# A change to a kernel

A Trainium2 kernel in raw Bass. Each change is traced through the code before it is run; then its result is given, and at the end why.

## The inputs

From the reference program:

~~~python
D_MODEL = 1024
BATCH = 1
SEQ = 256
DEPTH = 2
N_META = 16
BLOCK = 128
PAD = BLOCK - N_META
MLA_HEADS = 8
MLA_NOPE = 64
MLA_ROPE = 32
MLA_QK = MLA_NOPE + MLA_ROPE
MLA_V = 64
Q_LORA = 384
KV_LORA = 256
ROPE_BASE = 10000.0
FOX_HEADS = 8
FOX_DIM = 64
CONV_WIDTH = 3
D_FF = 4 * D_MODEL
EPS = 1e-6
NEG = -1e30
N_EVEN = (DEPTH + 1) // 2
N_ODD = DEPTH // 2
ATTN_SPLITS = (Q_LORA, KV_LORA, MLA_ROPE, FOX_HEADS * FOX_DIM, FOX_HEADS * FOX_DIM, FOX_HEADS * FOX_DIM, FOX_HEADS)
ATTN_IN = Q_LORA + KV_LORA + MLA_ROPE + 3 * FOX_HEADS * FOX_DIM + FOX_HEADS
MIX_OUT = MLA_HEADS * MLA_V + FOX_HEADS * FOX_DIM
N_MIXERS = 2
N_ATTN_LAYERS = (DEPTH + 1) // 2
N_MLSTM_LAYERS = DEPTH // 2
DA_HEADS = 8
DA_HEAD_DIM = 64
DA_V_DIM = 2 * DA_HEAD_DIM
DA_PROJ = 3 * DA_HEADS * 2 * DA_HEAD_DIM
Q_BLOCK = 128
REL_BUCKETS = 32
REL_MAX_DIST = 128
ML_HEADS = 4
ML_V_DIM = D_MODEL // ML_HEADS
ML_QK_DIM = ML_V_DIM // 2
ML_CHUNK = 64
CONV_WIDTH_2 = 4
D_FF_2 = 4 * D_MODEL
def setup_inputs(seed=0):
    out = dict(first_inputs(seed))
    for name, value in second_inputs(seed + 1).items():
        if name != "x":
            out[name + "_2"] = value
    return out
def setup_inputs(seed=0):
    import zlib
    import numpy as np
    out = dict(_drawn_inputs(seed))
    spreads = {}
    factors = {'g_mix': 3.331,
     'g_mlp': 3.057,
     'g_cq': 8.0,
     'g_ckv': 8.0,
     'g_q_mla': 8.0,
     'g_k_mla': 8.0,
     'g_q_fox': 8.0,
     'g_k_fox': 8.0,
     'b_forget': 64.0,
     'attn_lambda_q1_2': 200.0,
     'attn_lambda_k1_2': 3.395,
     'attn_lambda_q2_2': 23.208,
     'mlstm_norm_2': 13.216,
     'mlstm_b_i_2': 200.0,
     'mlstm_conv_b_2': 200.0,
     'mlstm_head_norm_2': 128.321,
     'rel_bias_2': 4.664,
     'attn_norm_2': 8.0,
     'attn_lambda_k2_2': 8.0,
     'attn_subln_2': 8.0,
     'mlp_norm_2': 8.0,
     'mlstm_conv_w_2': 4.613}
    for name, (base, spread) in spreads.items():
        noise = np.random.default_rng([zlib.crc32(name.encode()), seed]).standard_normal(out[name].shape)
        drawn = base * np.exp(spread * noise) if base else spread * noise
        out[name] = __import__('jax').numpy.asarray(drawn.astype(out[name].dtype))
    for name, factor in factors.items():
        out[name] = (out[name] * factor).astype(out[name].dtype)
    return out
~~~

## The kernel

This version passes the check below. Parts that the changes do not touch are left out, as marked.

~~~python
from contextlib import ExitStack
import concourse.bass as bass
from concourse import mybir
F32 = mybir.dt.float32
F32R = mybir.dt.float32r
ALU = mybir.AluOpType
ACT = mybir.ActivationFunctionType
P = 128
D = 1024
KB = D // P
N_META, SEQ = 16, 256
T = N_META + SEQ
# ... lines 13 to 19 left out
TQ = 96
NT = 3
HEADS = 8
NOPE, ROPE, QK, DV = 64, 32, 96, 64
Q_LORA, KV_LORA = 384, 256
CQB, CKVB = Q_LORA // P, KV_LORA // P
FOX = 64
# ... lines 27 to 29 left out
S = SEQ
TS = S // P
# ... lines 32 to 36 left out
RAW = 4
RING = 4
PSR = 4
MISC = 4
# ... lines 41 to 74 left out
def plan():
    blocks, groups, base = [], 0, {}
    def add(stage, kind, count, per_group):
        nonlocal groups
        base[stage] = (len(blocks), groups)
        for n in range(count):
            blocks.append((kind, groups + n // per_group, n % per_group))
        groups += -(-count // per_group)
    add("a_in", "std", 4, 2)
    add("a_flog", "flog", 1, 1)
    add("a_rest", "std", 14, 2)
# ... lines 86 to 90 left out
    add("up0", "std", FB, 2)
    add("dn0", "std", FB, 2)
    add("c_in", "std", 3 * KB, 2)
# ... lines 94 to 103 stand in the diff
    add("m_in", "std", 4, 2)
    add("m_gate", "gate", 1, 1)
    add("m_rest", "std", 20, 2)
    add("m_out", "std", KB, 2)
    add("up3", "std", FB, 2)
    add("dn3", "std", FB, 2)
    return blocks, base
# ... lines 111 to 121 left out
def build(nc, d, out):
    blocks, base = plan()
    n_blocks = len(blocks)
    B = {k: v[0] for k, v in base.items()}
    G = {k: v[1] for k, v in base.items()}
# ... lines 127 to 129 left out
    counts = [("a_in", 19), ("a_uk", 16), ("a_of", 8), ("a_om", 8), ("up0", 32), ("dn0", 8), ("c_in", 24),
              ("c_out", 8), ("up1", 32), ("dn1", 8), ("d_in", 24), ("d_out", 8), ("up2", 32), ("dn2", 8),
# ... lines 132 to 140 left out
            ("b", row_b["attn_norm_2"]), ("b", row_b["mlp_norm_2"]), ("b", row_b["mlstm_norm_2"]),
            ("b", row_b["mlp_norm_2"] + 8), ("b", row_b["final_norm_2"])]
    MLP = [HALOED, LAST, LAST, LAST]
# ... lines 144 to 150 stand in the diff
            return ctx.enter_context(nc.semaphore(name))
        PS = ctx.enter_context(nc.psum_tensor("PS", [P, 8, 512], F32))
        raw = [sb(f"raw{i}", [P, 2 * D]) for i in range(RAW)]
# ... lines 154 to 158 left out
        ident, ones = sb("ident", [P, P]), sb("ones", [P, P])
# ... lines 160 to 166 left out
        lam = sb("lam", [P, 12])
# ... lines 168 to 173 left out
        with ExitStack() as s:
# ... lines 175 to 177 left out
            lam_in, lam_tmp = sb("lam_in", [P, 4, DV], F32, s), sb("lam_tmp", [P, 2, DV], F32, s)
        with ExitStack() as s:
# ... lines 180 to 184 left out
            vtok, otok = sb("vtok", [TQ, NT, 2 * HEADS * DV], F32, s), sb("otok", [TQ, 2, NT, P], F32, s)
# ... lines 186 to 192 left out
        with ExitStack() as s:
            cg, gg = sb("cg", [P, KB, T - HALO], F32, s), sb("gg", [P, KB, T - HALO], F32, s)
            cy, cs = sb("cy", [P, KB, S], F32, s), sb("cs", [P, 2, S], F32, s)
# ... lines 196 to 206 stand in the diff
        with ExitStack() as s:
            mz = sb("mz", [P, 3 * KB * S], F32, s)
            mqk, mt1 = sb("mqk", [P, KB * S], F32, s), sb("mt1", [P, KB * S], F32, s)
# ... lines 210 to 218 left out
        names = """w_hi w_lo w_used psum_read const_in vec_in x_in lam_in_s rel_in rel_out mask_in rel_spread bias_in sel_in
# ... lines 220 to 224 left out
            d_rt d_rtok d_zero d_hi d_lo d_s d_max d_exp d_ratio d_first d_prob d_t d_pt d_o d_osq d_ss d_ln d_rs d_res lam_dot lam_exp lam_done
            ms_done mg_zero m_scaled mq_first mq_conv mq_conv_odd mq_odd_step mq_log mq_arg mq_exp mq_done ms_log ms_arg m_vt m_vtok mg_abs mg_ln mg_rows mg_t mg_u
            m_bc m_arg m_w m_causal m_s m_pr m_nd m_em m_abs m_dmax m_rden m_hn m_hsq m_ss m_ln m_rs m_out""".split()
        Z = {n: sem(n) for n in names}
        w_hi, w_lo, w_used, psum_read = Z["w_hi"], Z["w_lo"], Z["w_used"], Z["psum_read"]
        block = ctx.enter_context(nc.Block())
        def std(ap):
# ... lines 232 to 246 left out
        def part_view(buf, b):
            kind = blocks[b][0]
            r = buf[b % RING]
            if kind == "std":
                return std(r[:, :])
            if kind == "flog":
                return std(r[:, :])[:, :, 0:HEADS]
            if kind == "gate":
                return std(r[:, :])[:, :, 0:64].rearrange("p k (a c) -> p k a c", a=2)[:, :, :, 0:ML_HEADS]
# ... lines 256 to 261 left out
        def at(buf, n, tok):
            if isinstance(buf, tuple):
# ... lines 264 to 270 left out
            return hid2[:, n * 2 * count:(n + 1) * 2 * count].rearrange("p (a t) -> p a t", a=2)
        def d_map(buf, n, m):
# ... lines 273 to 278 stand in the diff
            which, col = GAIN[n]
            return (vec_a if which == "a" else vec_b)[:, bass.ds(k + col, 1)]
# ... lines 281 to 284 left out
        def f32(ap):
            return ap.bitcast(F32)
        def kpn(w):
            return w.rearrange("(k p) n -> p k n", p=P)
        def bank(stage, o):
            if stage == "d_in":
# ... lines 291 to 295 left out
        N_D = HEADS * TS
# ... lines 297 to 305 left out
        QK_LOG = (2, 4, 8, 10, 13, 14, 16, 17)
# ... lines 307 to 311 left out
        D_AT = (12, 16, 19, 22)
        G_AT = (15, 19)
# ... lines 314 to 318 left out
        LATENT = {13: 4, 15: 2, 16: 3, 17: 0, 18: 1}
        LATENT_SQ = (act_r[:, 0, :], act_r[:, 1, :], act_s[:, 0, :], act_s[:, 1, :], tmp[:, 0, :])
# ... lines 321 to 337 stand in the diff
            return j - (j > 4) - (j > 14)
        def z_mla(v):
# ... lines 340 to 342 left out
        def d_z(j):
            return (act_r, act_s)[j // 2 % 2][:, j % 2, 0:S]
        def d_zs(j):
            return (act_r, act_s)[j // 2 % 2][:, :, 0:S]
        def tiles_at(table, s):
            return [n for n, at_step in enumerate(table) if at_step == s]
# ... lines 349 to 353 left out
        def _(sp):
            def load(g, src, i=0, width=2 * P, kbs=KB):
                if g >= RAW:
                    sp.wait_ge(w_lo, i + (last_block[g - RAW] + 1))
                dst = raw[g % RAW][:, 0:kbs * width].rearrange("p (k c) -> p k c", k=kbs)
                sp.dma_start(dst, src).then_inc(raw_ready[g % RAW], 16)
# ... lines 360 to 408 left out
        def _(act):
            A = nc.scalar.activation
            def split_hi(b, i=0, per=8):
# ... lines 412 to 417 left out
                A(part_view(whi, b), raw_view(b), ACT.Copy).then_inc(w_hi, 1)
            def split_hi_half(b, half):
# ... lines 420 to 423 left out
                ins = A(half_view(part_view(whi, b), half), half_view(raw_view(b), half), ACT.Copy)
                if half:
                    ins.then_inc(w_hi, 1)
            def rms(idx, dst, width, count, done, upto):
                act.wait_ge(Z["norm_mm"], idx + 1)
                A(lnv[:, 0:count], PS[:, MISC, 0:count], ACT.Ln, bias=eps[:, 0:1], scale=1.0 / width).then_inc(Z["norm_ln"], 1)
                act.wait_ge(Z["norm_ln"], idx + 1)
                A(dst[:, 0:count], lnv[:, 0:count], ACT.Exp, scale=-0.5).then_inc(done, 1)
# ... lines 432 to 437 left out
            def residual(n, k, tok, ready, i=0):
# ... lines 439 to 441 left out
                if n < 8:
                    A(at(xh, kk, tok), at(h, kk, tok), ACT.Copy, scale=gain(n, kk)).then_inc(Z["x_hi"], 1)
# ... lines 444 to 492 left out
            for n, name in enumerate(("attn_lambda_q1_2", "attn_lambda_k1_2", "attn_lambda_q2_2", "attn_lambda_k2_2")):
                act.dma_start(lam_in[:, n, :], bass.AP(d[name].tensor, 0, [[0, P], [1, DV]])).then_inc(Z["lam_in_s"], 16)
# ... lines 495 to 501 left out
            A(lam[:, 2:4], lam[:, 0:2], ACT.Exp).then_inc(Z["lam_exp"], 1)
# ... lines 503 to 520 left out
            def head_rstd(u):
# ... lines 522 to 525 left out
                A(ars[:, u % 4, :], PS[:, MISC, 0:T], ACT.Ln, bias=eps[:, 0:1] if fox else 0.0,
                  scale=1.0 / FOX if fox else 1.0 / QK).then_inc(Z["hln"], 1)
                act.wait_ge(Z["hln"], u + 1)
                A(ars[:, u % 4, :], ars[:, u % 4, :], ACT.Exp, scale=-0.5).then_inc(Z["hrs"], 1)
# ... lines 530 to 540 left out
            for j in range(A_LEAD):
# ... lines 542 to 551 left out
                if j == 5:
                    act.wait_ge(Z["fg_abs"], 1)
                    A(fgate[:, 2, :], fgate[:, 1, :], ACT.Exp, scale=-1.0).then_inc(Z["fg_ln"], 1)
                    act.wait_ge(Z["fg_ln"], 1)
                    A(fgate[:, 2, :], fgate[:, 2, :], ACT.Ln, bias=1.0).then_inc(Z["fg_ln"], 1)
# ... lines 557 to 561 left out
            for n in range(-1, N_A + 3):
# ... lines 563 to 567 left out
                if n >= 8 and (n - 8) % (2 * NT) == 0:
                    p = (n - 8) // (2 * NT)
                    act.wait_ge(Z["a_ot"], p + 1)
                    A(at(yh, (p + 4) % 8, FULL), PS[:, SIDE, 0:T], ACT.Copy).then_inc(Z["y_hi"], 1)
# ... lines 572 to 579 left out
                if 2 <= n <= 12 and n % 2 == 0:
                    act.wait_ge(psum_read, j + 1)
                    if j in LATENT:
                        c = LATENT[j]
                        g = va("g_cq", c) if c < CQB else va("g_ckv", c - CQB)
                        A(at(ch, c, FULL), a_z(z_in(j))[:, 0:T], ACT.Copy, scale=g).then_inc(Z["c_hi"], 1)
# ... lines 586 to 588 left out
                if n == 10:
                    act.wait_ge(Z["c_row"], 2)
                    A(lnv[:, :], rstd2[:, :], ACT.Ln).then_inc(Z["c_ln"], 1)
                    act.wait_ge(Z["c_ln"], 1)
                    A(lnv[:, :], lnv[:, :], ACT.Exp, scale=-0.5).then_inc(Z["c_ln"], 1)
# ... lines 594 to 603 left out
            for j in range(3 * KB):
                f = j % KB
                split_hi(B["c_in"] + j + RING)
                if KB <= j < 2 * KB:
                    act.wait_ge(psum_read, O["c_in"] + j + 1)
                    A(cy[:, f, :], gg[:, f, 0:S], ACT.Copy, scale=va("conv_w", f)).then_inc(Z["cc_w0"], 1)
                if j >= 2 * KB:
                    act.wait_ge(Z["cs_ready"], f + 1)
                    A(at(yh, f, LAST), cs[:, f % 2, :], ACT.Copy).then_inc(Z["y_hi"], 1)
            out_proj("c_out", 3, LAST)
            mlp(1, LAST)
            act.wait_ge(w_used, B["d_in"])
# ... lines 616 to 619 left out
            def d_exp(n):
                act.wait_ge(Z["d_max"], n + 1)
                if n >= 2:
                    act.wait_ge(Z["d_prob"], n - 1)
                for m in range(2):
                    A(d_map(d_e, n, m), d_map(d_sm, n, m), ACT.Exp, scale=-1.0, bias=d_st[:, 1, 2 * n + m:2 * n + m + 1],
                      accum_out=d_st[:, 2, 2 * n + m:2 * n + m + 1]).then_inc(Z["d_exp"], 1)
            def d_weigh(n):
                act.wait_ge(Z["d_ratio"], n + 1)
                if n >= 2:
                    act.wait_ge(Z["d_t"], n - 1)
                A(d_a[:, n % 2, 0:P * (n % TS + 1)], d_map(d_e, n, 0), ACT.Copy, scale=d_st[:, 4, 2 * n:2 * n + 1]).then_inc(Z["d_first"], 1)
# ... lines 632 to 640 stand in the diff
                    act.wait_ge(Z["d_ss"], hd - 1)
                A(d_sq[:, hd % 2, :], PS[:, O_BANK[hd], 0:S], ACT.Square).then_inc(Z["d_osq"], 1)
            def d_rstd(hd):
                act.wait_ge(Z["d_ss"], hd + 1)
                if hd >= 2:
                    act.wait_ge(Z["d_res"], hd - 1)
# ... lines 647 to 652 stand in the diff
            for s in range(D_STEPS):
                for n in tiles_at(D_S_AT, s - 4):
                    d_prob_t(n)
                for hd in tiles_at(D_H_AT, s - 1):
                    d_square(hd)
                for hd in tiles_at(D_H_AT, s - 2):
                    d_rstd(hd)
                for hd in tiles_at(D_H_AT, s - 3):
                    d_y_hi(hd)
                if s < D_STEPS - 1:
                    split_hi(B["d_in"] + s + RING)
                for n in tiles_at(D_S_AT, s - 1):
                    d_exp(n)
                for n in tiles_at(D_S_AT, s - 2):
                    d_weigh(n)
                for z in tiles_at(D_QK_AT, s - 1):
                    act.wait_ge(psum_read, O["d_in"] + s)
                    which, hd = D_QK[z]
# ... lines 671 to 692 stand in the diff
            out_proj("d_out", 5, LAST)
            mlp(2, LAST)
            act.wait_ge(w_used, B["m_in"])
            act.dma_start(sel[:, :], d["c_sel"]).then_inc(Z["sel_in"], 16)
            norm(6, LAST)
            def log_sum(t, x, done, n):
                A(t, x, ACT.Abs).then_inc(done, 1)
                act.wait_ge(done, n + 1)
                A(t, t, ACT.Exp, scale=-1.0).then_inc(done, 1)
                act.wait_ge(done, n + 2)
                A(t, t, ACT.Ln, bias=1.0).then_inc(done, 1)
            def gate_exp(f):
                act.wait_ge(Z["ms_arg"], f + 1)
                A(zb(og, f), zb(og, f), ACT.Exp).then_inc(Z["ms_done"], 1)
# ... lines 707 to 711 left out
            def m_y_hi(hd):
                act.wait_ge(Z["m_out"], hd + 1)
                yv = y2.rearrange("p (k a t) -> p k a t", k=KB, a=2)[:, 2 * hd:2 * hd + 2, 0, N_META:T]
                A(yv, m_h[:, hd % 2, :, :], ACT.Copy).then_inc(Z["y_hi"], 1)
# ... lines 716 to 719 left out
            def m_weights(hd):
                act.wait_ge(Z["m_bc"], hd + 1)
                for t in range(TS):
                    act.wait_ge(Z["m_arg"], TS * hd + t + 1)
                    A(m_e[:, hd % 2, t, t * P:S], m_e[:, hd % 2, t, t * P:S], ACT.Exp).then_inc(Z["m_w"], 1)
                A(m_em[:, hd % 2, :], PS[:, 5, S:2 * S], ACT.Copy, scale=-1.0).then_inc(Z["m_em"], 1)
            def m_den_log(hd):
                r = hd % 2
                act.wait_ge(Z["m_nd"], 2 * hd + 1)
                A(m_d[:, r, :], PS[:, MISC, 0:S], ACT.Abs).then_inc(Z["m_abs"], 1)
                act.wait_ge(Z["m_abs"], 2 * hd + 1)
                A(m_d[:, r, :], m_d[:, r, :], ACT.Ln, bias=eps[:, 1:2]).then_inc(Z["m_abs"], 1)
            def m_den_exp(hd):
                r = hd % 2
                act.wait_ge(Z["m_dmax"], hd + 1)
                A(m_d[:, r, :], m_d[:, r, :], ACT.Exp, scale=-1.0).then_inc(Z["m_rden"], 1)
# ... lines 736 to 739 left out
            def m_rstd(hd):
                r = hd % 2
                act.wait_ge(Z["m_ss"], hd + 1)
                A(m_rs[:, r, :], PS[:, MISC, S:2 * S], ACT.Ln, bias=eps[:, 0:1], scale=1.0 / ML_V).then_inc(Z["m_ln"], 1)
                act.wait_ge(Z["m_ln"], hd + 1)
                A(m_rs[:, r, :], m_rs[:, r, :], ACT.Exp, scale=-0.5).then_inc(Z["m_rs"], 1)
            def qk_log(c):
                if c in QK_POOL:
                    act.wait_ge(Z["mq_conv_odd"], QK_POOL.index(c) + 1)
                else:
                    act.wait_ge(Z["mq_conv"], QK_DVE.index(c) + 1)
# ... lines 751 to 753 left out
            def qk_exp(c):
                f = M_Z[QK_AT[c]]
                act.wait_ge(Z["mq_arg"], c + 1)
                A(zb(mt1, f), zb(mt1, f), ACT.Exp).then_inc(Z["mq_exp"], 1)
            def conv_first(c):
                f = M_Z[QK_AT[c]]
                act.wait_ge(psum_read, O["m_in"] + QK_AT[c] + 1)
# ... lines 761 to 775 stand in the diff
                    act.wait_ge(Z["mg_ln"], 1)
                    A(mgate[:, 2, :], mgate[:, 2, :], ACT.Exp, scale=-1.0).then_inc(Z["mg_ln"], 1)
                    act.wait_ge(Z["mg_ln"], 2)
                    A(mgate[:, 2, :], mgate[:, 2, :], ACT.Ln, bias=1.0).then_inc(Z["mg_ln"], 1)
                split_hi(B["m_in"] + j + RING)
                if j - 1 in ROW_AT:
# ... lines 782 to 797 stand in the diff
            m_den_log(3)
# ... lines 799 to 809 stand in the diff
            out_proj("m_out", 7, LAST)
            mlp(3, LAST)
            norm(8, LAST)
            for a in range(TS):
                act.wait_ge(Z["out_t"], 2 * a + 1)
                A(x_tok[:, a, 0:512], PS[:, 2 * a, :], ACT.Copy).then_inc(Z["out_left"], 1)
        @block.vector
        def _(dve):
            V = nc.vector
            steps = [0]
            def step(ins):
                steps[0] += 1
                ins.then_inc(Z["dve_step"], 1)
# ... lines 823 to 827 left out
            def refine(idx, r, width, count):
                t, r = rstd2[:, 0:count], r[:, 0:count]
                stt(t, PS[:, MISC, 0:count], width * EPS, r, ALU.add, ALU.mult).then_inc(Z["norm_read"], 1)
# ... lines 831 to 839 left out
            def split_lo(b, i=0, per=8):
# ... lines 841 to 843 left out
                V.tensor_tensor(part_view(wlo, b), raw_view(b), f32(part_view(whi, b)), ALU.subtract).then_inc(w_lo, 1)
            def split_lo_half(b, half):
                dve.wait_ge(w_hi, b + 1)
                ins = V.tensor_tensor(half_view(part_view(wlo, b), half), half_view(raw_view(b), half),
                                      f32(half_view(part_view(whi, b), half)), ALU.subtract)
                if half:
                    ins.then_inc(w_lo, 1)
# ... lines 851 to 873 left out
            def mlp(m, tok):
                up, dn, c0 = f"up{m}", f"dn{m}", FB * m
                with dve.Fori(0, FB // 8) as i:
                    def hid_low(j):
                        dve.wait_ge(Z["hid_hi"], i * 8 + (c0 + j + 1))
                        dve.wait_ge(Z["hid_sq"], i * 8 + (2 + c0 + j + 1))
                        V.tensor_tensor(hid(hl, i * 8 + j, tok[1]), act_s[:, j % 2, 0:tok[1]],
                                        f32(hid(hh, i * 8 + j, tok[1])), ALU.subtract).then_inc(Z["hid_ready"], 1)
# ... lines 882 to 925 left out
            V.memset(ones[:, :], 1.0).then_inc(Z["const_set"], 1)
# ... lines 927 to 934 left out
            V.tensor_scalar(rel_rows[:, :], PS[0:HEADS, 2, 0:3 * P], float(DV) ** 0.5, None, ALU.mult).then_inc(Z["pro_ev"], 1)
# ... lines 936 to 946 left out
            for n in range(2):
                V.tensor_tensor_reduce(out=lam_tmp[:, n, :], in0=lam_in[:, 2 * n, :], in1=lam_in[:, 2 * n + 1, :], scale=1.0,
                                       scalar=0.0, op0=ALU.mult, op1=ALU.add, accum_out=lam[:, n:n + 1]).then_inc(Z["lam_dot"], 1)
# ... lines 950 to 957 left out
            def fox_norm(u):
# ... lines 959 to 961 left out
                for e in range(2):
                    half = slice(FOX * e, FOX * e + FOX)
                    ins = stt((aq, ak)[k][0:FOX, 2 * a + e, :], z[half, 0:T], gqs[half, 2 * k:2 * k + 1], ars[half, u % 4, :],
                              ALU.mult, ALU.mult)
                ins.then_inc(Z["hnorm"], 1)
# ... lines 967 to 987 left out
            def latent_low(j):
                c = LATENT[j]
                g = va("g_cq", c) if c < CQB else va("g_ckv", c - CQB)
                dve.wait_ge(Z["c_hi"], sorted(LATENT).index(j) + 1)
                stt(at(cl, c, FULL), a_z(z_in(j))[:, 0:T], g, f32(at(ch, c, FULL)), ALU.mult, ALU.subtract).then_inc(Z["c_lo"], 1)
# ... lines 993 to 1037 left out
            def a_turn(n):
# ... lines 1039 to 1043 left out
                dst = a_pT[:, n % 2, 0:(i + 1) * TQ].rearrange("p (k t) -> p k t", t=TQ)[:, :, 0:rows]
                V.tensor_copy(dst, src).then_inc(Z["a_pt"], 1)
            def a_scale(hd):
# ... lines 1047 to 1052 left out
                V.tensor_tensor(otok[:, p % 2, :, DV * (hd % 2):DV * (hd % 2) + DV],
                                PS[0:TQ, A_O_BANK, 0:NT * DV].rearrange("p (i c) -> p i c", i=NT),
                                a_st[:, 3, part].unsqueeze(2).broadcast_to((TQ, NT, DV)), ALU.mult).then_inc(Z["a_on"], 1)
# ... lines 1056 to 1066 left out
            for n in range(-1, N_A + 3):
# ... lines 1068 to 1118 left out
                if n >= 8 and (n - 8) % (2 * NT) == 0:
# ... lines 1120 to 1122 left out
                    V.tensor_tensor(at(yl, bl, FULL), PS[:, SIDE, 0:T], f32(at(yh, bl, FULL)), ALU.subtract).then_inc(Z["y_ready"], 1)
# ... lines 1124 to 1143 left out
            for j in range(3 * KB):
# ... lines 1145 to 1157 left out
                else:
# ... lines 1159 to 1166 left out
                    V.tensor_tensor(at(yl, f, LAST), cs[:, f % 2, :], f32(at(yh, f, LAST)), ALU.subtract).then_inc(Z["y_ready"], 1)
            out_proj("c_out", 3, LAST)
            dve.wait_ge(Z["lam_exp"], 1)
            step(V.tensor_tensor(lam[:, 4:5], lam[:, 3:4], lam[:, 2:3], ALU.subtract))
            step(V.tensor_scalar(lam[:, 5:6], lam[:, 4:5], LAMBDA_INIT, None, ALU.subtract))
            step(stt(lam[:, 8:9], lam[:, 5:6], -1.0, lam[:, 5:6], ALU.mult, ALU.max))
            step(V.tensor_scalar(lam[:, 8:9], lam[:, 8:9], 1.0, None, ALU.max))
            step(V.reciprocal(lam[:, 9:10], lam[:, 8:9]))
            step(mul(lam[:, 10:11], lam[:, 5:6], lam[:, 9:10]))
            step(mul(lam[:, 11:12], lam[:, 9:10], lam[:, 9:10]))
            V.tensor_scalar(lam[:, 7:8], lam[:, 11:12], EPS, 1e-37, ALU.mult, ALU.max).then_inc(Z["lam_done"], 1)
            step(V.tensor_scalar(lam[:, 6:7], vb("attn_subln_2"), 1.0 - LAMBDA_INIT, None, ALU.mult))
            mlp(1, LAST)
            norm(4, LAST)
            dve.wait_ge(w_used, B["d_in"])
            def d_max(n):
                i = n % TS
                w = P * (i + 1)
                dve.wait_ge(Z["d_s"], n + 1)
# ... lines 1186 to 1192 stand in the diff
            def d_ratio(n):
                pair = slice(2 * n, 2 * n + 2)
                dve.wait_ge(Z["d_exp"], 2 * n + 2)
                step(V.reciprocal(d_st[:, 3, pair], d_st[:, 2, pair]))
                mul(d_st[:, 4, pair], d_st[:, 3, pair], lam[:, 9:11]).then_inc(Z["d_ratio"], 1)
            def d_prob(n):
                w = P * (n % TS + 1)
                dve.wait_ge(Z["d_ratio"], n + 1)
                dve.wait_ge(Z["d_first"], n + 1)
# ... lines 1202 to 1208 stand in the diff
                    .then_inc(Z["d_res"], 1)
            def d_y_low(hd):
                dve.wait_ge(Z["y_hi"], 16 + hd + 1)
                V.tensor_tensor(at(yl, hd, LAST), d_o[:, hd % 2, :], f32(at(yh, hd, LAST)), ALU.subtract).then_inc(Z["y_ready"], 1)
            def d_read_values(p):
                dve.wait_ge(w_used, B["d_in"] + D_V_AT[p] + 1)
                if p == 0:
                    dve.wait_ge(Z["d_rtok"], 1)
                for a in range(TS):
                    V.tensor_scalar(dvt[:, a, p * 2 * P:(p + 1) * 2 * P], PS[:, bank("d_in", D_V_AT[p] - 1 + a), 0:S], d_rt[:, a:a + 1],
                                    None, ALU.mult).then_inc(psum_read, 1)
            def d_lows(z):
                which, hd = D_QK[z]
                zs = d_zs(z)
                if which == "q":
                    q = slice((hd - 1) * S, (hd + 1) * S)
# ... lines 1225 to 1239 stand in the diff
                    dve.wait_ge(Z["bias_in"], 16)
# ... lines 1241 to 1246 stand in the diff
                    if z >= 4:
                        dve.wait_ge(Z["d_lo"], z - 3)
                    dve.wait_ge(w_used, B["d_in"] + s + 1)
                    mul(d_z(z), PS[:, bank("d_in", s), 0:S], rstd[:, 0:S]).then_inc(psum_read, 1)
                for p in tiles_at(D_V_AT, s):
                    d_read_values(p)
                if s < D_STEPS - 1:
                    split_lo(B["d_in"] + s + RING)
                for z in tiles_at(D_QK_AT, s - 1):
# ... lines 1256 to 1272 stand in the diff
            mlp(2, LAST)
            norm(6, LAST)
            dve.wait_ge(w_used, B["m_in"])
# ... lines 1276 to 1302 left out
            def m_scale(hd):
                r = hd % 2
                dve.wait_ge(Z["m_rs"], hd + 1)
                dve.wait_ge(Z["m_hsq"], hd + 1)
                for a in range(2):
                    ins = stt(m_h[:, r, a, :], m_h[:, r, a, :], vb("mlstm_head_norm_2", 2 * hd + a), m_rs[:, r, :], ALU.mult, ALU.mult)
                ins.then_inc(Z["m_scaled"], 1)
# ... lines 1310 to 1315 left out
            def m_y_low(hd):
                dve.wait_ge(Z["y_hi"], 24 + hd + 1)
                yv = [y2.rearrange("p (k a t) -> p k a t", k=KB, a=2)[:, 2 * hd:2 * hd + 2, a, N_META:T] for a in (1, 0)]
                V.tensor_tensor(yv[0], m_h[:, hd % 2, :, :], f32(yv[1]), ALU.subtract).then_inc(Z["y_ready"], 1)
            def gate_arg(f):
                dve.wait_ge(Z["ms_log"], 3 * f + 3)
                stt(zb(og, f), zb(og, f), 0.0, act_r[:, f % 2, 0:S], ALU.min, ALU.subtract).then_inc(Z["ms_arg"], 1)
            def qk_arg(c):
                f = M_Z[QK_AT[c]]
                dve.wait_ge(Z["mq_log"], 3 * c + 3)
                stt(zb(mt1, f), zb(mqk, f), 0.0, act_s[:, c % 2, 0:S], ALU.min, ALU.subtract).then_inc(Z["mq_arg"], 1)
# ... lines 1327 to 1334 left out
            def m_gate_rows():
                step(V.tensor_scalar(mgate[:, 3, :], mgate[:, 1, :], vb("mlstm_b_f_2", 0, 0, ML_HEADS), 0.0, ALU.add, ALU.min))
                dve.wait_ge(Z["mg_ln"], 3)
                step(V.tensor_tensor(mgate[:, 3, :], mgate[:, 3, :], mgate[:, 2, :], ALU.subtract))
                dve.wait_ge(Z["mg_zero"], 1)
                step(V.tensor_tensor_scan(mgate[:, 4, :], mgate[:, 3, :], mgate[:, 8, :], 0.0, ALU.add, ALU.add))
                step(stt(mgate[:, 5, :], mgate[:, 0, :], vb("mlstm_b_i_2", 0, 0, ML_HEADS), mgate[:, 4, :], ALU.add, ALU.subtract))
# ... lines 1342 to 1345 left out
            def conv_rest(u):
# ... lines 1347 to 1351 left out
                for back in (1, 2, 3):
                    ins = stt(acc_f[:, back:], z_f[:, 0:S - back], vb("mlstm_conv_w_2", (3 - back) * KB + f), acc_f[:, back:],
                              ALU.mult, ALU.add)
                    if back < 3:
                        step(ins)
# ... lines 1357 to 1364 stand in the diff
                    dve.wait_ge(Z["mg_u"], 1)
                if j - 1 in ROW_AT:
                    m_args(ROW_AT.index(j - 1))
                if j - 1 in S_AT:
                    m_products(S_AT.index(j - 1))
                if j - 1 in D_AT:
                    m_divide(D_AT.index(j - 1))
                if j - 3 in D_AT:
                    m_scale(D_AT.index(j - 3))
                if j - 1 in O_AT:
                    gate_arg(O_AT.index(j - 1))
# ... lines 1376 to 1382 left out
                if j in CONV_AT:
                    conv_rest(CONV_AT.index(j))
                if j - 1 in QK_LOG:
# ... lines 1386 to 1391 stand in the diff
            split_lo(B["m_in"] + 22 + RING)
            gate_arg(5)
            m_divide(3)
# ... lines 1395 to 1405 stand in the diff
            out_proj("m_out", 7, LAST)
            mlp(3, LAST)
# ... lines 1408 to 1415 left out
        def _(pool):
            Gp = nc.gpsimd
            def sums(n, count, loop=False):
# ... lines 1419 to 1421 left out
                def add(k, i=0):
                    if n in (3, 5, 7) and k < KB - 1:
                        pool.wait_ge(w_used, B[("c_out", "d_out", "m_out")[n // 2 - 1]] + k + 2)
                        pool.wait_ge(Z["x_ready"], 8 * n + k + 1)
                    elif n in (2, 4, 6) and k < 3:
                        pool.wait_ge(w_used, i * 16 + (B[f"dn{n // 2 - 1}"] + (8, 15, 16)[k]))
                    pool.wait_ge(Z["sq_ready"], i * 4 + (8 * n + k + 1))
                    pool.wait_ge(Z["acc_ready"], i * 4 + (9 * n + k + 1))
                    Gp.tensor_tensor(acc[:, 0:count], acc[:, 0:count], sq[:, k % 2, 0:count], ALU.add).then_inc(Z["acc_ready"], 1)
# ... lines 1431 to 1479 left out
            for m in (1, 2, 3):
# ... lines 1481 to 1484 left out
                if m == 1:
                    pool.wait_ge(w_used, B["d_in"])
# ... lines 1487 to 1527 left out
        def _(pe):
            mm = nc.tensor.matmul
# ... lines 1530 to 1560 left out
            def norm(n, count, src=None):
# ... lines 1562 to 1567 left out
                mm(PS[:, MISC, 0:count], ones[:, :], acc[:, 0:count], start=True, stop=True).then_inc(Z["norm_mm"], 1)
# ... lines 1569 to 1605 left out
            mm(PS[0:HEADS, 2, 0:3 * P], rel[:, :], onehot[:, :], start=True, stop=True).then_inc(Z["pro_t"], 1)
# ... lines 1607 to 1745 left out
            for n in range(N_A + 2):
# ... lines 1747 to 1756 left out
                if n == 5:
                    pe.wait_ge(Z["c_sq"], 2)
                    pe.wait_ge(Z["hln"], HEADS)
                    mm(PS[:, MISC, 0:T], ones[NOPE:QK, :], kpe[NOPE:QK, 2, :], start=True, stop=True).then_inc(Z["c_sum"], 1)
# ... lines 1761 to 1793 left out
            def d_values_in(j):
# ... lines 1795 to 1797 left out
                for a in range(TS):
                    rows = (N_META + a * P, P)
                    dst = PS[:, bank("d_in", j - half + a), 0:S]
                    if half == 0:
                        free_bank("d_in", j + a)
                    for kk in range(KB // 2):
# ... lines 1804 to 1806 left out
                        mm(dst, at(xh, k, rows), w_h, start=first, stop=False)
                        mm(dst, at(xh, k, rows), w_l, start=False, stop=False)
                        last = mm(dst, at(xl, k, rows), w_h, start=False, stop=final)
                last.then_inc(w_used, 1)
            def d_rstd_tokens():
                pe.wait_ge(psum_read, O["d_in"] + 1)
                pe.wait_ge(Z["norm_read"], 4 + 1)
                for a in range(TS):
                    last = mm(PS[:, MISC, a:a + 1], rstd[0:1, a * P:(a + 1) * P], ident[0:1, 0:1], start=True, stop=True)
                last.then_inc(Z["d_rt"], 1)
            def d_scores(n):
                hd, i = n // TS, n % TS
                w = P * (i + 1)
                if n == 0:
# ... lines 1821 to 1833 stand in the diff
                    pe.wait_ge(Z["d_pt"], n)
                for k in range(n % TS + 1):
                    last = nc.tensor.transpose(PS[:, D_T_BANK, k * P:(k + 1) * P], d_a[:, n % 2, k * P:(k + 1) * P], ident[:, :])
                last.then_inc(Z["d_t"], 1)
            def d_output(n):
                hd, i = n // TS, n % TS
# ... lines 1840 to 1854 stand in the diff
                if hd >= 1:
                    pe.wait_ge(Z["d_ln"], hd)
# ... lines 1857 to 1862 stand in the diff
                    free_bank("d_out", j)
                    pe.wait_ge(w_lo, b + 1)
                    if j == 3:
                        pe.wait_ge(Z["d_res"], HEADS)
                for k in ks:
                    pe.wait_ge(Z["y_ready"], 16 + k + 1)
                    last = paired(b, k, at(yh, k, LAST), both(yh, k, LAST), PS[:, bank("d_out", j), :], k == 0, k == KB - 1)
                if ks[-1] == KB - 1:
                    last.then_inc(w_used, 1)
            for s in range(D_STEPS):
                if s in D_QK_AT:
                    linear("d_in", s, xh, xl, LAST, x_blocks(4) if s == 0 else None)
# ... lines 1875 to 1880 left out
                for n in tiles_at(D_O_AT, s):
                    d_output(n)
                for n in tiles_at(D_S_AT, s):
                    d_scores(n)
                for hd in tiles_at(D_H_AT, s - 1):
                    d_squares(hd)
# ... lines 1887 to 1906 stand in the diff
                d_out(j, range(KB))
            mlp(2, LAST)
            def m_value_tiles(hd):
# ... lines 1910 to 1917 left out
            def m_rows(hd):
# ... lines 1919 to 1923 left out
                for half, row in ((0, 9), (1, 7)):
                    last = mm(PS[:, 5, half * S:(half + 1) * S], sel[:, hd * P:(hd + 1) * P], mgate[:, row, :], start=True, stop=True)
# ... lines 1926 to 2036 left out
~~~

## The check

Each version is built for the chip and then run in the instruction-level simulator with its race detector on. The run must end, and the outputs must be finite and agree with the reference within bounds. A version can fail by a data race, a semaphore race, a deadlock, NaN or inf, wrong values, a read of memory that it has not written, or a refusal by the build. The simulator fills memory that was never written with NaN and refuses most reads of bytes that still belong to an earlier tile.

## Change 1, to the kernel above

~~~diff
--- before.py
+++ after.py
@@ -94,10 +94,8 @@
     add("c_out", "std", KB, 2)
     add("up1", "std", FB, 2)
     add("dn1", "std", FB, 2)
-    add("d_in", "std", 4, 2)
-    add("d_v0", "tok", 2, 2)
-    add("d_qk", "std", 12, 2)
-    add("d_v1", "tok", 6, 2)
+    add("d_in", "std", 16, 2)
+    add("d_v", "tok", 8, 2)
     add("d_out", "std", KB, 2)
     add("up2", "std", FB, 2)
     add("dn2", "std", FB, 2)
@@ -144,7 +142,7 @@
     UPW = [d["w_mlp_up"][0], d["w_mlp_up"][1], d["mlp_w1_2"][0], d["mlp_w1_2"][1]]
     DNW = [d["w_mlp_down"][0], d["w_mlp_down"][1], d["mlp_w2_2"][0], d["mlp_w2_2"][1]]
     with ExitStack() as ctx:
-        D_PT = 8
+        D_KEYS = 6
         def sb(name, shape, dt=F32, at=ctx):
             return at.enter_context(nc.sbuf_tensor(name, shape, dt))
         def sem(name):
@@ -196,11 +194,11 @@
         with ExitStack() as s:
             d_rt = sb("d_rt", [P, TS], F32, s)
             dqh, dql = sb("dqh", [P, KB * S], F32R, s), sb("dql", [P, KB * S], F32R, s)
-            dkh, dkl = sb("dkh", [P, KB, 2, S], F32R, s), sb("dkl", [P, KB, 2, S], F32R, s)
+            dkh, dkl = sb("dkh", [P, D_KEYS, 2, S], F32R, s), sb("dkl", [P, D_KEYS, 2, S], F32R, s)
             dvt = sb("dvt", [P, TS, D], F32, s)
             dbias = sb("dbias", [P, HEADS, S], F32, s)
             d_sm, d_e = sb("d_sm", [P, 3 * S], F32, s), sb("d_e", [P, 3 * S], F32, s)
-            d_a, d_pT = sb("d_a", [P, 2, S], F32, s), sb("d_pT", [P, D_PT, S], F32, s)
+            d_a, d_pT = sb("d_a", [P, 2, S], F32, s), sb("d_pT", [P, HEADS * 3 * P], F32, s)
             d_st = sb("d_st", [P, 5, 2 * HEADS * TS], F32, s)
             d_sq = tmp[:, :, 0:S]
             d_rs, d_o = sb("d_rs", [P, 2, S], F32, s), sb("d_o", [P, 2, S], F32, s)
@@ -273,6 +271,12 @@
             i = n % TS
             w = P * (i + 1)
             return buf[:, i * S + m * w:i * S + (m + 1) * w]
+        def d_tile_t(n, k=None):
+            i = n % TS
+            base = (n // TS * 3 + i) * P
+            return d_pT[:, base:base + P * (i + 1)] if k is None else d_pT[:, base + k * P:base + (k + 1) * P]
+        def d_score_bank(n):
+            return 7 if n < 12 and n % 2 else 5
         def zb(buf, n):
             return buf[:, bass.ds(n * S, S)]
         def gain(n, k):
@@ -321,17 +325,17 @@
         N_MLA = 2 * HEADS
         V_PE = {0: 2, 2: 3, 21: 4, 23: 5, 27: 6, 33: 7}
         USED = {2 * j - 25: j for j in range(13, 19)} | {14 + 2 * u: 19 + u for u in range(HEADS)} | {32 + 4 * u: 27 + u for u in range(4)}
-        D_COLS = ((0, 0), (1, 0), (2, 0), (0, 1), (1, 1), (0, 2), (1, 2), (0, 3), (1, 3), (2, 1), (2, 2), (2, 3))
+        D_COLS = ((0, 0), (1, 0), (0, 1), (1, 1), (0, 2), (1, 2), (0, 3), (1, 3), (2, 0), (2, 1), (2, 2), (2, 3))
         D_QK = (("q", 0), ("q", 1), ("k", 0), ("k", 1), ("q", 2), ("q", 3), ("k", 2), ("k", 3),
                 ("q", 4), ("q", 5), ("k", 4), ("k", 5), ("q", 6), ("q", 7), ("k", 6), ("k", 7))
-        D_QK_AT = (0, 1, 2, 3, 6, 7, 8, 9, 10, 11, 12, 13, 14, 15, 16, 17)
-        D_V_AT = (5, 19, 21, 23)
-        D_S_AT = (5, 6, 7, 8, 11, 12, 13, 14, 15, 16, 17, 18, 19, 20, 21, 22)
-        D_O_AT = (9, 10, 11, 12, 20, 20, 21, 21, 22, 22, 23, 23)
+        D_QK_AT = tuple(range(2 * KB))
+        D_V_AT = (17, 19, 21, 23)
+        D_S_AT = tuple(range(5, 5 + N_D))
+        D_O_AT = (18, 18, 19, 19, 20, 20, 21, 21, 22, 22, 23, 23)
         D_H_AT = D_O_AT[1::2]
         D_STEPS = 3 * KB
-        D_S_BANK, D_T_BANK = 5, 3
-        O_BANK = (6, 7, 6, 7, 6, 7, 5, 3)
+        D_T_BANK = 3
+        O_BANK = (6, 7, 6, 7, 5, 6, 7, 3)
         def a_z(e):
             return az[:, e % N_Z, :]
         def z_in(j):
@@ -632,9 +636,7 @@
             def d_prob_t(n):
                 w = P * (n % TS + 1)
                 act.wait_ge(Z["d_t"], n + 1)
-                if n >= D_PT:
-                    act.wait_ge(Z["d_o"], n - D_PT + 1)
-                A(d_pT[:, n % D_PT, 0:w], PS[:, D_T_BANK, 0:w], ACT.Copy).then_inc(Z["d_pt"], 1)
+                A(d_tile_t(n), PS[:, D_T_BANK, 0:w], ACT.Copy).then_inc(Z["d_pt"], 1)
             def d_square(hd):
                 act.wait_ge(Z["d_o"], 2 * hd + 2)
                 if hd >= 2:
@@ -647,6 +649,13 @@
                 A(d_rs[:, hd % 2, :], PS[:, MISC, 0:S], ACT.Ln, bias=lam[:, 7:8], scale=1.0 / P).then_inc(Z["d_ln"], 1)
                 act.wait_ge(Z["d_ln"], hd + 1)
                 A(d_rs[:, hd % 2, :], d_rs[:, hd % 2, :], ACT.Exp, scale=-0.5).then_inc(Z["d_rs"], 1)
+            def d_rstd_last():
+                act.wait_ge(Z["d_ss"], HEADS - 1)
+                act.wait_ge(Z["d_res"], HEADS - 2)
+                A(d_rs[:, :, :], PS[:, MISC, :].rearrange("p (a s) -> p a s", a=2), ACT.Ln, bias=lam[:, 7:8], scale=1.0 / P)\
+                    .then_inc(Z["d_ln"], 1)
+                act.wait_ge(Z["d_ln"], HEADS - 1)
+                A(d_rs[:, :, :], d_rs[:, :, :], ACT.Exp, scale=-0.5).then_inc(Z["d_rs"], 1)
             def d_y_hi(hd):
                 act.wait_ge(Z["d_res"], hd + 1)
                 A(at(yh, hd, LAST), d_o[:, hd % 2, :], ACT.Copy).then_inc(Z["y_hi"], 1)
@@ -671,22 +680,20 @@
                     if which == "q":
                         A(zb(dqh, hd), d_z(z), ACT.Copy).then_inc(Z["d_hi"], 1)
                     else:
-                        A(dkh[0:DV, hd, 0, :], d_z(z)[0:DV, :], ACT.Copy)
-                        A(dkh[DV:P, hd, 1, :], d_z(z)[DV:P, :], ACT.Copy).then_inc(Z["d_hi"], 1)
-            d_prob_t(13)
-            d_weigh(15)
+                        if hd >= D_KEYS:
+                            act.wait_ge(Z["d_s"], TS * (hd - D_KEYS + 1))
+                        A(dkh[0:DV, hd % D_KEYS, 0, :], d_z(z)[0:DV, :], ACT.Copy)
+                        A(dkh[DV:P, hd % D_KEYS, 1, :], d_z(z)[DV:P, :], ACT.Copy).then_inc(Z["d_hi"], 1)
+            d_prob_t(15)
+            d_square(5)
             d_rstd(4)
-            d_square(5)
-            d_prob_t(14)
             d_y_hi(3)
-            d_prob_t(15)
             d_square(6)
+            d_square(7)
             d_rstd(5)
             d_y_hi(4)
-            d_square(7)
-            d_rstd(6)
+            d_rstd_last()
             d_y_hi(5)
-            d_rstd(7)
             d_y_hi(6)
             d_y_hi(7)
             split_hi(B["d_in"] + D_STEPS - 1 + RING)
@@ -761,15 +768,11 @@
                 A(zb(mqk, f), zb(mz, f), ACT.Identity, bias=vb("mlstm_conv_b_2", f), scale=vb("mlstm_conv_w_2", 3 * KB + f))\
                     .then_inc(Z["mq_first"], 1)
             for j in range(M_LAST):
-                if j - 1 in G_AT:
-                    m_y_hi(G_AT.index(j - 1))
                 if j - 1 in V_AT:
                     m_value_copy(V_AT.index(j - 1))
                 if j - 1 in D_AT:
                     m_den_log(D_AT.index(j - 1))
                     m_den_exp(D_AT.index(j - 1))
-                if j - 3 in D_AT:
-                    m_rstd(D_AT.index(j - 3))
                 if j == M_GATE + 2:
                     act.wait_ge(psum_read, O["m_in"] + M_GATE + 1)
                     A(mgate[:, 2, :], mgate[:, 1, :], ACT.Abs, bias=vb("mlstm_b_f_2", 0, 0, ML_HEADS)).then_inc(Z["mg_ln"], 1)
@@ -782,16 +785,19 @@
                     m_weights(ROW_AT.index(j - 1))
                 if j in CONV_AT:
                     conv_first(QK_DVE[CONV_AT.index(j)])
+                if j - 2 in QK_LOG:
+                    qk_exp(QK_LOG.index(j - 2))
+                if j - 1 in G_AT:
+                    m_y_hi(G_AT.index(j - 1))
                 if j in QK_LOG:
                     qk_log(QK_LOG.index(j))
-                if j - 2 in QK_LOG:
-                    qk_exp(QK_LOG.index(j - 2))
                 if j - 1 in O_AT:
                     gate_exp(O_AT.index(j - 1))
+                if j - 2 in D_AT:
+                    m_rstd(D_AT.index(j - 2))
                 if j in O_AT:
                     gate_log(O_AT.index(j), j)
             m_value_copy(3)
-            m_rstd(2)
             split_hi(B["m_in"] + 22 + RING)
             gate_exp(4)
             gate_log(5, 22)
@@ -799,11 +805,11 @@
             gate_exp(5)
             m_den_exp(3)
             split_hi(B["m_in"] + 23 + RING)
+            m_y_hi(2)
             gate_log(6, 23)
-            m_y_hi(2)
+            m_rstd(3)
             gate_log(7, 24)
             gate_exp(6)
-            m_rstd(3)
             gate_exp(7)
             split_hi(B["m_in"] + 24 + RING)
             m_y_hi(3)
@@ -1186,7 +1192,7 @@
                 if n >= 2:
                     dve.wait_ge(Z["d_exp"], 2 * (n - 1))
                 for m in range(2):
-                    ins = V.tensor_tensor_reduce(out=d_map(d_sm, n, m), in0=PS[:, D_S_BANK, m * w:m * w + w],
+                    ins = V.tensor_tensor_reduce(out=d_map(d_sm, n, m), in0=PS[:, d_score_bank(n), m * w:m * w + w],
                                                  in1=dbias[:, n // TS, S - w:S], scale=-float(DV) ** -0.5, scalar=-3 * NEG,
                                                  op0=ALU.add, op1=ALU.min, accum_out=d_st[:, 1, 2 * n + m:2 * n + m + 1])
                 ins.then_inc(Z["d_max"], 1)
@@ -1202,7 +1208,7 @@
                 stt(d_a[:, n % 2, 0:w], d_map(d_e, n, 1), d_st[:, 4, 2 * n + 1:2 * n + 2], d_a[:, n % 2, 0:w],
                     ALU.mult, ALU.add).then_inc(Z["d_prob"], 1)
             def d_scale(hd):
-                dve.wait_ge(Z["d_rs"], hd + 1)
+                dve.wait_ge(Z["d_rs"], min(hd + 1, HEADS - 1))
                 if hd >= 2:
                     dve.wait_ge(Z["y_ready"], 16 + hd - 1)
                 stt(d_o[:, hd % 2, :], PS[:, O_BANK[hd], 0:S], lam[:, 6:7], d_rs[:, hd % 2, :], ALU.mult, ALU.mult)\
@@ -1225,15 +1231,13 @@
                     V.tensor_tensor(dql[:, q].rearrange("p (f s) -> p f s", f=2), zs[:, :, :],
                                     f32(dqh[:, q]).rearrange("p (f s) -> p f s", f=2), ALU.subtract).then_inc(Z["d_lo"], 2)
                 else:
-                    V.tensor_tensor(dkl[0:DV, hd - 1:hd + 1, 0, :], zs[0:DV, :, :], f32(dkh[0:DV, hd - 1:hd + 1, 0, :]), ALU.subtract)
-                    V.tensor_tensor(dkl[DV:P, hd - 1:hd + 1, 1, :], zs[DV:P, :, :], f32(dkh[DV:P, hd - 1:hd + 1, 1, :]), ALU.subtract)\
-                        .then_inc(Z["d_lo"], 2)
+                    ks = slice((hd - 1) % D_KEYS, (hd - 1) % D_KEYS + 2)
+                    V.tensor_tensor(dkl[0:DV, ks, 0, :], zs[0:DV, :, :], f32(dkh[0:DV, ks, 0, :]), ALU.subtract)
+                    V.tensor_tensor(dkl[DV:P, ks, 1, :], zs[DV:P, :, :], f32(dkh[DV:P, ks, 1, :]), ALU.subtract).then_inc(Z["d_lo"], 2)
             for s in range(D_STEPS):
                 if s == 3:
                     dve.wait_ge(Z["d_rt"], 1)
                     V.tensor_copy(d_rt[:, :], PS[:, MISC, 0:TS]).then_inc(Z["d_rtok"], 1)
-                for hd in tiles_at(D_H_AT, s - 2):
-                    d_scale(hd)
                 for n in tiles_at(D_S_AT, s - 3):
                     d_prob(n)
                 for n in tiles_at(D_S_AT, s - 1):
@@ -1241,6 +1245,8 @@
                     d_max(n)
                 for n in tiles_at(D_S_AT, s - 2):
                     d_ratio(n)
+                for hd in tiles_at(D_H_AT, s - 2):
+                    d_scale(hd)
                 for hd in tiles_at(D_H_AT, s - 3):
                     d_y_low(hd)
                 for z in tiles_at(D_QK_AT, s):
@@ -1256,17 +1262,14 @@
                     if z % 2:
                         dve.wait_ge(Z["d_hi"], z + 1)
                         d_lows(z)
-            d_ratio(15)
-            d_prob(14)
-            d_prob(15)
+            d_scale(4)
             d_y_low(3)
-            d_scale(4)
+            d_scale(5)
             d_y_low(4)
-            d_scale(5)
+            d_scale(6)
+            d_scale(7)
             d_y_low(5)
-            d_scale(6)
             d_y_low(6)
-            d_scale(7)
             d_y_low(7)
             split_lo(B["d_in"] + D_STEPS - 1 + RING)
             out_proj("d_out", 5, LAST)
@@ -1357,8 +1360,6 @@
                     else:
                         ins.then_inc(Z["mq_conv"], 1)
             for j in range(M_LAST):
-                if j - 1 in G_AT:
-                    m_y_low(G_AT.index(j - 1))
                 if j == ROW_AT[0] + 1:
                     dve.wait_ge(Z["mg_t"], 1)
                     V.tensor_copy(m_u[:, :, :].rearrange("p a c -> p (a c)"), PS[:, MISC, 0:TS * ML_HEADS]).then_inc(Z["mg_u"], 1)
@@ -1386,6 +1387,8 @@
                     qk_arg(QK_LOG.index(j - 1))
                 if j in G_AT:
                     m_gated(G_AT.index(j))
+                if j - 1 in G_AT:
+                    m_y_low(G_AT.index(j - 1))
             m_scale(2)
             gate_arg(4)
             m_read(22)
@@ -1395,11 +1398,11 @@
             m_read(23)
             m_gated(2)
             split_lo(B["m_in"] + 23 + RING)
-            gate_arg(6)
             m_y_low(2)
             m_read(24)
+            gate_arg(6)
+            m_scale(3)
             gate_arg(7)
-            m_scale(3)
             m_gated(3)
             m_y_low(3)
             split_lo(B["m_in"] + 24 + RING)
@@ -1821,13 +1824,13 @@
                     pe.wait_ge(Z["d_zero"], 4)
                 if i == 0:
                     pe.wait_ge(Z["d_lo"], 4 * (hd // 2) + 4)
-                if n >= 1:
-                    pe.wait_ge(Z["d_max"], n)
+                if n >= 2:
+                    pe.wait_ge(Z["d_max"], n if n >= 13 else n - 1)
                 q = slice(hd * S + i * P, hd * S + (i + 1) * P)
-                dst = PS[:, D_S_BANK, 0:2 * w].rearrange("p (m s) -> p m s", m=2)
-                mm(dst, dqh[:, q], dkh[:, hd, :, 0:w], start=True, stop=False)
-                mm(dst, dqh[:, q], dkl[:, hd, :, 0:w], start=False, stop=False)
-                mm(dst, dql[:, q], dkh[:, hd, :, 0:w], start=False, stop=True).then_inc(Z["d_s"], 1)
+                dst = PS[:, d_score_bank(n), 0:2 * w].rearrange("p (m s) -> p m s", m=2)
+                mm(dst, dqh[:, q], dkh[:, hd % D_KEYS, :, 0:w], start=True, stop=False)
+                mm(dst, dqh[:, q], dkl[:, hd % D_KEYS, :, 0:w], start=False, stop=False)
+                mm(dst, dql[:, q], dkh[:, hd % D_KEYS, :, 0:w], start=False, stop=True).then_inc(Z["d_s"], 1)
             def d_transpose(n):
                 pe.wait_ge(Z["d_prob"], n + 1)
                 if n >= 1:
@@ -1840,15 +1843,19 @@
                 pe.wait_ge(Z["d_pt"], n + 1)
                 if i == 0:
                     pe.wait_ge(psum_read, O["d_in"] + D_V_AT[hd // 2] + 1)
-                    if 2 <= hd < 6:
+                    if hd == 1:
+                        pe.wait_ge(Z["d_max"], 12)
+                    elif hd in (2, 3):
                         pe.wait_ge(Z["d_res"], hd - 1)
-                    elif hd == 6:
+                    elif hd == 4:
                         pe.wait_ge(Z["d_max"], N_D)
+                    elif hd in (5, 6):
+                        pe.wait_ge(Z["d_res"], hd - 2)
                     elif hd == 7:
                         pe.wait_ge(Z["d_pt"], N_D)
                 for k in range(i + 1):
                     last = mm(PS[:, O_BANK[hd], i * P:(i + 1) * P], dvt[:, k, hd * P:(hd + 1) * P],
-                              d_pT[:, n % D_PT, k * P:(k + 1) * P], start=(k == 0), stop=(k == i))
+                              d_tile_t(n, k), start=(k == 0), stop=(k == i))
                 last.then_inc(Z["d_o"], 1)
             def d_squares(hd):
                 pe.wait_ge(Z["d_osq"], hd + 1)
@@ -1857,6 +1864,10 @@
                 else:
                     pe.wait_ge(Z["d_rtok"], 1)
                 mm(PS[:, MISC, 0:S], ones[:, :], d_sq[:, hd % 2, :], start=True, stop=True).then_inc(Z["d_ss"], 1)
+            def d_squares_last():
+                pe.wait_ge(Z["d_osq"], HEADS)
+                pe.wait_ge(Z["d_ln"], HEADS - 2)
+                mm(PS[:, MISC, :].rearrange("p (a s) -> p a s", a=2), ones[:, :], d_sq[:, :, :], start=True, stop=True).then_inc(Z["d_ss"], 1)
             def d_out(j, ks):
                 b = B["d_out"] + j
                 if ks[0] == 0:
@@ -1887,20 +1898,14 @@
                 for n in tiles_at(D_S_AT, s - 3):
                     d_transpose(n)
             d_out(0, range(3))
-            d_transpose(14)
-            d_transpose(15)
-            d_out(1, range(3))
-            for n in range(12, 15):
+            for n in range(12, N_D):
                 d_output(n)
             d_squares(5)
+            d_out(1, range(3))
             for j in range(2):
                 d_out(j, range(3, 4))
-            d_output(15)
-            d_squares(6)
-            for j in range(2):
-                d_out(j, range(4, 5))
-            d_squares(7)
-            for k in range(5, KB):
+            d_squares_last()
+            for k in range(4, KB):
                 for j in range(2):
                     d_out(j, range(k, k + 1))
             for j in range(2, KB):
~~~

### Trace

1. Hunks in order.
 - plan: d_in becomes 16 std blocks, d_v 8 tok; before 4 std, 2 tok, 12 std, 6 tok. Groups of 2.
 - D_PT removed, D_KEYS = 6; dkh/dkl [P,6,2,S]; d_pT [P, 8*3*128]; d_tile_t, d_score_bank added.
 - Tables D_COLS, D_QK_AT 0..15, D_V_AT 17,19,21,23, D_S_AT 5..20, D_O_AT 18,18,..23,23, O_BANK (6,7,6,7,5,6,7,3).
 - ACT: d_prob_t without the d_o wait; d_rstd_last; key ring wait on d_s; new tail; m loop reordered.
 - DVE: d_max bank; d_scale wait min(hd+1,7); key lows by ring; d_scale moved after d_ratio; new tail; m_y_low moved; m tail.
 - PE: d_scores waits and banks; d_output waits; d_squares_last; new tail.

2. Space: dkh and dkl shrink from 8 to 6 heads: 2*2*256*4 bytes each, 4096 x 2 = 8192 bytes saved. d_pT goes from 8*256*4 = 8192 to 3072*4 = 12288, +4096. Net shrink, closed.

3. D_COLS. D_COLS has 12 entries, one per group (24 blocks / 2). Groups 0..7 are q/k pairs in order (0,0),(1,0),(0,1),(1,1),(0,2),(1,2),(0,3),(1,3). D_QK pairs: q01, k01, q23, k23, q45, k45, q67, k67. They agree. Groups 8..11 are (2,0..3), values, matching D_V_AT 17,19,21,23. d_v base is block 16, and tok blocks pair 16,17. Are other uses of B["d_v0"] left? The loader lines are left out; the printed lines use only B["d_in"]. Closed as far as printed.

4. Key ring. Head 6 overwrites slot 0, head 7 slot 1. ACT at z=14 (k,6) waits d_s >= 2*(6-6+1) = 2, head 0's scores; head 7 waits 4. z=14 is at step 15 act side s=15. Scores n=0..3 are at PE steps 5..8, so done. dkl written by DVE d_lows(15) for heads 6,7: ks = slice(0,2). DVE waits d_hi >= 16, which follows ACT's d_s >= 4 wait, so ordered. hd=5: (4)%6=4, slice(4,6). hd=3: slice(2,4). The zeros of the opposite halves: d_zero 4 covers the whole buffers; its memsets are on Pool lines left out, but the halves untouched by the ring (0 half DV:P) stay zero. Written halves depend on [half] only: good.

5. Score readiness. d_scores(n), i==0: d_lo >= 4*(hd//2)+4. d_lo after pair of q and k lows: each +2; order z=1 (2), z=3 (4), so heads 0,1 need 4; n=12 (head 6) needs 16, given at z=15. z=15 arrives at step 15; lows at DVE step 16. PE n=12 at step 17: fine. Head 2 (n=4) at step 9 needs 8: z=7 at step 7, lows step 8. Head 4 (n=8) at step 13: z=11, lows at 12. All forward.

6. Score banks. n<12 odd use bank 7, even 5; n>=12 all use 5. PE waits d_max >= n-1 for n 2..12, n for n>=13. n=2 needs score 0 read: d_max>=1. n=12 reuses bank 5, last n=10: d_max >= 11. n=13 reuses 12: d_max>=13. Good. Does bank 7 collide with bank("d_in", ·)? bank() body is left out; O_BANK before already used 6,7 and PSR=4 with MISC=4, T bank 3, S bank 5. In d_in, bank uses then lie within 0..2 presumably; output bank 7 was used in flight in the earlier version from step 9, while d_in ran. Bank 7 is therefore free during d_in after step 9, at least. For n=1 at step 6, bank 7's prior use: SIDE or c/mlp phase; the printed lines do not show bank 7 in mlp. Score n=1 comes at step 6, after norm(4), whose rstd was needed. Previous mlp dn1 accumulations were read in the residuals before x_ready, which PE waited on at step 0. Closed.

7. O_BANK. hd0 -> 6, first d_in use after free. hd1 -> 7, must wait d_max of n=11: d_max >= 12. Present. hd2 -> 6 waits d_res >= 1, hd3 -> 7 d_res >= 2, hd4 -> 5 waits d_max >= 16; hd5 -> 6, last was hd2: d_res >= 3 = hd-2. hd6 -> 7, last hd3: d_res >= 4. hd7 -> 3 waits d_pt >= 16 (T bank read). All good. d_res is after both d_square and d_scale reads? d_res is incremented by DVE after d_rs, after ACT squares. d_square's read of the bank precedes d_osq, d_ss, d_ln. Ordered.

8. Deadlock test in the loop. D_O_AT: step 18: n=0,1; 19: n=2,3; 20: head 2; 21: head 3; 22: head 4 (n=8,9); 23: head 5 (n=10,11). Tail: n=12..15. D_H_AT = 18,19,20,21,22,23,23? D_O_AT[1::2] has only 12 entries -> 6 heads: 18,...,23. Each listed once. PE d_output(0) at step 18 needs psum_read O+18: value block for step 17, DVE read at step 17. Fine. d_output(2) at step 19 needs d_max>=12: n=11 at PE 16, DVE 17. Fine. PE step 20, head 2: d_res >= 1. d_res(0) from DVE step 18+2 = 20, d_scale(0), needs d_rs(0): ACT step 20 (D_H_AT s-2), needs d_ss(0): PE step 19 d_squares after d_output. DVE step 20's items before d_scale: d_prob(s-3=17 -> n=12), d_max (19 -> n=14, needs d_s 15 from PE step 19), d_ratio(18 -> n=13, needs d_exp on ACT).

9. ACT step 20 order: d_prob_t (s-4 = 16: n=11) needs d_t 12; d_square (s-1=19: hd1) needs d_o 4, PE step 19; d_rstd(hd0); d_y_hi (s-3=17: none); split_hi; d_exp(n=14) needs d_max 15; d_weigh(13).10. DVE step 20 up to `d_scale(0)` has no dependency later than PE step 19 and ACT step 20's d_rstd, so d_res(0) arrives and PE step 20 proceeds. Step 22 (head 4) needs d_max >= 16, given at DVE step 21; step 23 (head 5) needs d_res >= 3, given at DVE step 22. The loop closes.

11. d_pT: head stride 3*128, i=0 takes 128 columns, i=1 takes 256 after it; n=15 ends at (7*3+1)*128+256 = 3072. No reuse, so the removed d_o wait is not needed.

12. PE and ACT tails. PE: d_out(0, 0..2) needs y_ready 19, from d_y_low(2) at DVE step 23. d_output(12) needs d_res >= 4, from d_scale(3) at step 23; d_output(14) needs d_pt 16, from ACT's first tail call. d_squares(5) needs d_osq 6 and d_ln 5: ACT's d_square(5), d_rstd(4). d_square(7) needs d_o 16 and d_ss 6: met. d_squares_last needs d_osq 8, d_ln 6; d_out with k = 3 needs y_ready 20, from d_y_low(3). d_rstd_last needs d_ss 7 and d_res 6, so d_scale(5): met. Its Ln gives d_ln 7, its Exp d_rs 7. The final matmul is 2*256 = 512 columns, one bank, legal.

13. DVE tail. The order is now d_scale(4), d_y_low(3), d_scale(5), d_y_low(4), d_scale(6), d_scale(7), d_y_low(5), d_y_low(6), d_y_low(7). d_scale keeps `if hd >= 2: dve.wait_ge(Z["y_ready"], 16 + hd - 1)`. Does every wait precede its own increment?
 - hd=4: needs 19; lows 0, 1, 2 give 19.
 - hd=5: needs 20; low 3 gives 20.
 - hd=6: needs 21; low 4 gives 21.
 - hd=7: needs 22. Only lows 0..4 have run, so the value is 21. The sixth increment is d_y_low(5), which stands after d_scale(7) on the same engine.

14. Can another increment supply the 22? The base of 16 comes from the a and c phases, eight blocks each, and PE's `pe.wait_ge(Z["y_ready"], 16 + k + 1)` counts d heads exactly from 16. In the d phase the printed increment of y_ready is in d_y_low alone. Removed order: d_y_low(5) stood before d_scale(6) and d_scale(7), so the wait was met. The wait also guards real data: d_o slot 7 % 2 = 1 still holds head 5, which d_y_low(5) has not read.

15. Consequence: DVE sits in d_scale(7). d_res stays at 7, ACT passes d_y_hi(5) and d_y_hi(6) and stops at d_y_hi(7) on d_res 8, PE stops at k = 5 on y_ready 22. No engine can move.

16. Remaining places, briefly. In the m loop, ACT m_y_hi now follows split_hi and qk_exp, DVE m_y_low ends the step after m_gated; m_rstd moves one step earlier, with m_ss produced in left-out lines. None is reached before the stop. The d_in bank mapping is also left out.

17. The score-bank, output-bank and key-ring changes carry their waits. The certain fault on every schedule is DVE's d_scale(7) waiting for y_ready 22, which only its own later d_y_low(5) brings. The forecast is that the run stops in the differential-attention tail, as a deadlock.

Verdict before the run: it deadlocks (chance of passing: 3 in 100).

### Result

The version deadlocked.

~~~text
DeadlockException: Deadlock detected!
simulate(): machine quiescent with 42 timeline(s) still parked — deadlock:
  core 0 I-12691: parked on SemWait { wait: SyncWait { sync_type: semaphore, id: 136, ant_name: Some("y_ready"), wait_mode: sem_ge_imm, wait_value: Some(22), wait_reg: None }, receive_overhead_ns: 29 }
  core 0 I-15006: parked on SemWait { wait: SyncWait { sync_type: semaphore, id: 105, ant_name: Some("w_lo"), wait_mode: sem_ge_reg, wait_value: None, wait_reg: Some("SP_tmp_407") }, receive_overhead_ns: 0 }
  core 0 I-2567: parked on SemWait { wait: SyncWait { sync_type: semaphore, id: 194, ant_name: Some("d_res"), wait_mode: sem_ge_imm, wait_value: Some(8), wait_reg: None }, receive_overhead_ns: 8 }
  core 0 I-6140: parked on SemWait { wait: SyncWait { sync_type: semaphore,
~~~

## Trying a fix

Steps 13 to 15 found this fault. The first parked line waits for `y_ready` 22, which is `d_scale(7)`; the `d_res` 8 line is `d_y_hi(7)` waiting behind it. The text is cut in its fourth entry. The repair must place `d_y_low(5)` before `d_scale(7)`, keeping the wait that guards `d_o`.

~~~diff
--- before.py
+++ after.py
@@ -1268,6 +1268,6 @@
             d_y_low(4)
             d_scale(6)
+            d_y_low(5)
             d_scale(7)
-            d_y_low(5)
             d_y_low(6)
             d_y_low(7)
~~~

After `d_scale(6)`, `d_y_low(5)` needs only `d_y_hi(5)`, which follows `d_rstd_last` and needs `d_res` 6. It brings `y_ready` to 22, so `d_scale(7)` may overwrite head 5's `d_o` slot. The combined `d_rs` increment already covers both last heads. No count or space changes. The remaining risk is the part never reached: the moved m-loop calls, whose producers are partly left out, and any left-out wait on the shortened `d_ln` count. The printed waits there close, so passing is likely. Chance of passing: 86 in 100.

The patched version passed the check.

The run confirms that the swap removes the deadlock and that the m loop passes; the patched version was not run on a chip. It cures the fault, keeps the wait and gives up only the adjacent `d_scale(6)` and `d_scale(7)`. "which is `d_scale(7)`" is not shown: the message names no engine, and PE waits for the same 22 at k = 5. The forecast's m loop rested partly on left-out lines.

## Why change 1 failed

The rule comes from the code: one engine issues its stream in order, so an increment that stands behind a wait in that stream cannot satisfy it.

What protected these lines before the change was the order of the old tail, which ran `d_y_low(5)` before `d_scale(6)`, and so before `d_scale(7)` too.

A chip would hang too: the Trainium skill's page on debugging hangs lists unsatisfiable semaphore waits as a cause, and its PSUM page calls VectorE's queue strict FIFO.

The trace in hindsight. Step 13 decided it, and steps 14 and 15 hold with it.

Step 6 is false in "output bank 7 was used in flight in the earlier version from step 9". The old `D_O_AT` gives head 1, the first bank 7 head, steps 11 and 12; bank 6 begins at 9. Its "free during d_in after step 9" therefore lacks support for steps 9 and 10. Step 8 is false in "D_O_AT[1::2] has only 12 entries": `D_O_AT` has 12 entries and the slice has six; its six heads stand.

Step 6 also guessed at `bank()` ("0..2 presumably") and at the mlp banks, all left out. Steps 3 and 16 rested on left-out loader and m lines. The patched version keeps the bank 7 scores and the m loop's new order and passed, so the simulator raised nothing there.

To carry over. When calls in one engine's stream are reordered, take each wait on a semaphore that the same engine raises: the part of its count that no other engine supplies must come from increments that stand earlier in that stream. Look above all where a two-slot buffer makes one head wait on the head two before.
